# A change to a kernel

A Trainium2 kernel in raw Bass. Each change is traced through the code before it is run; then its result is given, and at the end why.

## The inputs

From the reference program:

~~~python
D_MODEL = 1024
BATCH = 1
SEQ = 256
DEPTH = 1
N_HEADS = 8
HEAD_DIM = D_MODEL // (2 * N_HEADS)
V_DIM = 2 * HEAD_DIM
ATT_QK_WIDTH = N_HEADS * 2 * HEAD_DIM
ATT_V_WIDTH = N_HEADS * V_DIM
ROPE_DIM = HEAD_DIM // 4
ROPE_THETA = 500000.0
Q_BLOCK = 128
POOL_WINDOWS = (2, 4, 8, 16)
N_POOL_GROUPS = 4
POOL_GROUP_IN = 128
POOL_WIDTH = N_POOL_GROUPS * POOL_GROUP_IN
POOL_GROUP_OUT = D_MODEL // N_POOL_GROUPS
N_BRANCHES = 2
D_FF = 4 * D_MODEL
IN_WIDTH = 2 * ATT_QK_WIDTH + ATT_V_WIDTH + POOL_WIDTH + N_BRANCHES * D_MODEL
RMS_EPS = 1e-6
MEM_LEN = 256
HEAD_DIM_2 = 64
NSA_HEADS = D_MODEL // 128
NSA_KV_HEADS = NSA_HEADS // 4
NSA_GROUP = NSA_HEADS // NSA_KV_HEADS
NSA_WIDTH = NSA_HEADS * HEAD_DIM_2
NSA_KV_WIDTH = NSA_KV_HEADS * HEAD_DIM_2
CMP_BLOCK = 32
CMP_STRIDE = 16
CMP_HIDDEN = 2 * HEAD_DIM_2
SLC_BLOCK = 64
N_SELECT = 8
WINDOW = 256
NSA_QBLOCK = SLC_BLOCK
GLA_HEADS = 4
GLA_DK = 64
GLA_DV = 128
GLA_KEY_WIDTH = GLA_HEADS * GLA_DK
GLA_GATE_RANK = 16
def setup_inputs(seed=0):
    out = dict(first_inputs(seed))
    for name, value in second_inputs(seed + 1).items():
        if name != "x":
            out[name + "_2"] = value
    return out
def setup_inputs(seed=0):
    import zlib
    import numpy as np
    out = dict(_drawn_inputs(seed))
    spreads = {}
    factors = {'lam_k1': 3.466,
     'lam_q2': 3.657,
     'subln_g': 5.096,
     'norm_mlp_g': 2.691,
     'ln_mix_g_2': 3.661,
     'nsa_gate_b_2': 5.892,
     'cmp_pos_k_2': 8.0,
     'gla_b_alpha_2': 3.26,
     'gla_norm_g_2': 8.0,
     'ln_x_g_2': 8.0,
     'ln_mem_g_2': 8.0,
     'ln_ffn_g_2': 13.692,
     'conv_b_2': 18.196,
     'ln_final_g_2': 7.948,
     'cmp_pos_v_2': 3.666}
    for name, (base, spread) in spreads.items():
        noise = np.random.default_rng([zlib.crc32(name.encode()), seed]).standard_normal(out[name].shape)
        drawn = base * np.exp(spread * noise) if base else spread * noise
        out[name] = __import__('jax').numpy.asarray(drawn.astype(out[name].dtype))
    for name, factor in factors.items():
        out[name] = (out[name] * factor).astype(out[name].dtype)
    return out
~~~

## The kernel

This version passes the check below. Parts that the changes do not touch are left out, as marked.

~~~python
import math
from contextlib import ExitStack
import numpy as np
import concourse.bass as bass
from concourse import mybir
F32 = mybir.dt.float32
I32 = mybir.dt.int32
ALU = mybir.AluOpType
ACT = mybir.ActivationFunctionType
AX = mybir.AxisListType.X
EPS = 1e-6
F32R = mybir.dt.float32r
NLOW = 4
NHIGH = 4
UNIT = 2048
ROPE_THETA = 500000.0
TWO_PI = 2.0 * math.pi
C1 = 6.28125
C2 = float(np.float32(np.round((TWO_PI - C1) * 2 ** 21) / 2 ** 21))
C3 = float(np.float32(TWO_PI - C1 - C2))
# ... lines 21 to 28 stand in the diff
_at = 0
for _name, _width in (("ident", 128), ("cm", 256), ("dist", 384), ("cdist", 30), ("cmask", 30), ("up", 128),
                      ("un", 128), ("reset", 256), ("freq", 8)):
    CONST[_name] = (_at, _width)
    _at += _width
NCONST = _at
NPOOL = 1536
def shape_constants():
    c = np.zeros((128, NCONST + NPOOL), np.float32)
# ... lines 38 to 55 left out
    put("reset", np.broadcast_to((np.arange(256) % 64 != 0), (128, 256)))
    put("freq", np.broadcast_to(np.float32(ROPE_THETA) ** (-np.arange(0, 16, 2, dtype=np.float32) / 16), (128, 8)))
    pool = np.zeros((128, 4, 3, 128), np.float64)
    for g, w in enumerate((2, 4, 8, 16)):
        for n, (so, to) in enumerate(((0, 0), (0, 128), (128, 128))):
# ... lines 61 to 64 left out
class Tok:
    def __init__(self, eng=None, sem=None, val=None):
        self.eng, self.sem, self.val, self.sig = eng, sem, val, False
class Prog:
    def __init__(self, nc, ctx):
# ... lines 70 to 72 left out
        self.sem = {e: ctx.enter_context(nc.semaphore("s_" + e)) for e in self.q}
# ... lines 74 to 78 left out
    def dma(self, eng, fns, after, sem):
        for fn in fns:
            self.dmas[sem] = self.dmas.get(sem, 0) + 16
            self.q[eng].append((fn, tuple(after), None, sem))
        return Tok(sem=sem, val=self.dmas[sem])
    def emit(self):
        for q in self.q.values():
            for _, after, _, _ in q:
                for t in after:
                    if t.sem is None:
# ... lines 89 to 96 left out
        def run(name):
            def body(eng):
                seen = {}
                for fn, after, t, dsem in self.q[name]:
                    need = {}
                    for a in after:
                        s = a.sem if a.sem is not None else self.sem[a.eng]
# ... lines 104 to 113 left out
                    elif t.sig:
                        ins.then_inc(self.sem[name], 1)
# ... lines 116 to 124 left out
        self.free = []
# ... lines 126 to 144 left out
    def take(self):
        b = self.b[self.n % len(self.b)]
        self.n += 1
        return b
def two_blocks(nc, A, out):
    ctx = ExitStack()
    with ctx:
        P = Prog(nc, ctx)
        def sb(name, *shape, dt=F32):
            return ctx.enter_context(nc.sbuf_tensor(name, list(shape), dt))
        def sem(name):
            return ctx.enter_context(nc.semaphore(name))
        def mm(o, l, r, start, stop, after=()):
            return P.put("pe", lambda: nc.tensor.matmul(o, l, r, start=start, stop=stop,
                                                        skip_group_check=True), after)
        def tr(o, i, after=()):
            n = i.shape[0]
            return P.put("pe", lambda: nc.tensor.transpose(o, i, ident[0:n, 0:n]), after)
        def act(o, i, f, after=(), bias=0.0, scale=1.0, acc=None):
# ... lines 164 to 166 left out
        def tt(o, a, b, op, after=()):
            return P.put("dve", lambda: nc.vector.tensor_tensor(o, a, b, op), after)
        def gtt(o, a, b, op, after=()):
# ... lines 170 to 174 left out
        def stt(o, a, s, b, op0, op1, after=()):
            return P.put("dve", lambda: nc.vector.scalar_tensor_tensor(o, a, s, b, op0, op1), after)
        def cp(o, a, after=()):
            return P.put("dve", lambda: nc.vector.tensor_copy(o, a), after)
        def acp(o, a, after=()):
            return act(o, a, ACT.Copy, after)
        def rmax(o, a, after=()):
            return P.put("dve", lambda: nc.vector.reduce_max(o, a, AX), after)
        def rsum(o, a, after=()):
            return P.put("dve", lambda: nc.vector.reduce_sum(o, a, AX), after)
        def recip(o, a, after=()):
            return P.put("dve", lambda: nc.vector.reciprocal(o, a), after)
        def load(eng, name, *pairs, after=()):
            e = {"sp": nc.sync, "act": nc.scalar, "pool": nc.gpsimd}[eng]
            return P.dma(eng, [(lambda d=d, s=s: e.dma_start(d, s)) for d, s in pairs], after, sem("l_" + name))
# ... lines 190 to 198 left out
        X = sb("X", 128, 2, 1024)
# ... lines 200 to 202 left out
        HT = Split(HTh[:], HTl[:], HTf[:])
# ... lines 204 to 206 left out
        psc = grow
        subg = sb("subg", 128, 128)
        glag = sb("glag", 128, 128)
        gateb = sb("gateb", 128, 24)
        lamv = sb("lamv", 128, 4, 64)
        wpool = sb("wpool", 128, 4, 256)
        walp = sb("walp", 16, 256)
        w2 = sb("w2", 128, 3, 64)
        VR = sb("VR", 128, 2, 128)
        VC = sb("VC", 128, 2, 88)
        posi = sb("posi", 128, 2, dt=I32)
# ... lines 218 to 238 left out
        PS = ctx.enter_context(nc.psum_tensor("PS", [128, 8, 512], F32))
        big = Banks([PS[:, i, :] for i in range(4)])
        scb = Banks([])
        scb.half = [Bank(PS[:, 4, :]), Bank(PS[:, 5, :])]
        scb.b = [Pair(scb.half, PS[:, 4:6, :])]
        tpb = Banks([PS[:, 6, :]])
        ob = Banks([PS[:, 7, :]])
        small = Banks([])
        small.b = [tpb.b[0], ob.b[0]]
        plan = []
        def v3(ap, K, n):
            return ap[:, 0:K * n].rearrange("p (k n) -> p k n", k=K)
        def block_of(w, k0, K, c0, n):
            return w[128 * k0:128 * (k0 + K), c0:c0 + n].rearrange("(k p) n -> p k n", p=128)
        def planned(key, w, k0, K, c0, n):
            plan.append((key, K, n, [(lambda a: v3(a, K, n), block_of(w, k0, K, c0, n))]))
        def plan_wide(key, w, c0, n=1024):
            for c in range(c0, c0 + n, 512):
                for k0 in range(0, w.shape[0] // 128, 4):
                    planned(key, w, k0, 4, c, 512)
        def plan_tall(key, w, c0, n):
            for c in range(c0, c0 + n, 256):
                planned(key, w, 0, 8, c, 256)
        def plan_rows(key, w):
            for k0 in range(0, w.shape[0] // 128, 2):
                planned(key, w, k0, 2, 0, 1024)
        w1, w2_ = A["w_in"][0], A["w_in_2"][0]
# ... lines 266 to 271 left out
        plan_wide("out", A["w_out"][0], 0)
        plan_tall("up", A["w_up"][0], 0, 4096)
        plan_rows("down", A["w_down"][0])
        plan_tall("kx", A["w_xkv_2"][0], 0, 512)
        plan_wide("vx", A["w_xkv_2"][0], 512, 512)
# ... lines 277 to 284 left out
        plan.append(("small", 8, 40, [(lambda a: v3(a, 8, 40)[:, :, 0:24], block_of(w2_, 0, 8, 1280, 24)),
                                      (lambda a: v3(a, 8, 40)[:, :, 24:40], block_of(w2_, 0, 8, 2840, 16))]))
        planned("w1k", A["cmp_w1_k_2"][0], 0, 16, 0, 128)
        planned("qkb", w2_, 0, 8, 1304, 256)
        planned("w1v", A["cmp_w1_v_2"][0], 0, 16, 0, 128)
        planned("qkb", w2_, 0, 8, 1560, 256)
        plan_wide("vb", w2_, 1816, 512)
        plan_wide("rb", w2_, 2328, 512)
        plan_tall("merge", w2_, 2856, 2048)
        for c in range(0, 1024, 512):
            planned("bn", A["w_branch_nsa_2"][0], 0, 4, c, 512)
            planned("bg", A["w_branch_gla_2"][0], 0, 4, c, 512)
        plan_wide("out2", A["w_out_2"][0], 0)
        plan_tall("xq", A["w_xq_2"][0], 0, 512)
        plan_wide("xo", A["w_xo_2"][0], 0)
        for j in range(11):
            planned("up2", A["w_up_2"][0], 0, 8, 256 * j, 256)
            planned("up2", A["w_up_2"][0], 0, 8, 2816 + 256 * j, 256)
        plan_rows("down2", A["w_down_2"][0])
        low_sem = [sem(f"low_s{i}") for i in range(NLOW)]
        loaded, ready, done = [], [], []
        state = {"ev": 0}
        def load_unit():
            m = len(loaded)
            key, K, n, pieces = plan[m]
            slot = low[m % NLOW][0]
            free = [done[m - NLOW]] if m >= NLOW else []
            loaded.append(P.dma("sp", [(lambda d=f(slot[:]), src=src: nc.sync.dma_start(d, src))
                                       for f, src in pieces], free, low_sem[m % NLOW]))
        def split_unit():
            m = len(ready)
            key, K, n, _ = plan[m]
            f, r = low[m % NLOW]
            h = high[m % NHIGH]
            free = [done[m - NHIGH]] if m >= NHIGH else []
# ... lines 320 to 326 stand in the diff
            m = len(done)
            while len(loaded) < min(len(plan), m + NLOW):
                load_unit()
            while upto is not None and len(ready) < min(len(plan), upto, m + NHIGH):
                split_unit()
        def take(key, skip=0):
            m = len(done) + skip
            assert plan[m][0] == key, (plan[m][0], key)
            while len(loaded) < min(len(plan), len(done) + NLOW):
                load_unit()
            while len(ready) < min(len(plan), m + 3, len(done) + NHIGH):
                split_unit()
            K, n = plan[m][1:3]
            return Split(v3(high[m % NHIGH][:], K, n), v3(low[m % NLOW][1][:], K, n),
                         v3(low[m % NLOW][0][:], K, n)), ready[m]
        def mm3(o, l, r, first, last, after=()):
            mm(o, l.hi, r.hi, first, False, after)
            mm(o, l.hi, r.lo, False, False)
            return mm(o, l.lo, r.hi, False, last)
        def split_psum(dst, src, after, free=()):
# ... lines 347 to 351 left out
        def evac(o, a, after, scale=None):
            state["ev"] ^= 1
            return acp(o, a, after) if state["ev"] else cp(o, a, after)
        def dep(after, k, i):
            return after(k, i) if callable(after) else after
        def wide(key, hT, after, fin, K=8, pool=None):
            bs = [(pool or big).take() for _ in range(2)]
            for k0 in range(0, K, 4):
                w, t = take(key)
                for i in range(2):
                    for k in range(4):
                        m = mm3(bs[i].ap, hT[:, k0 + k, i * 128:i * 128 + 128], w[:, k, :], k0 + k == 0,
                                k0 + k == K - 1, [*t, *dep(after, k0 + k, i), *(bs[i].free if k0 == 0 else [])])
                    if i == 1:
                        done.append(m)
                    if k0 == K - 4:
                        fin(i, bs[i], m)
                    yield
        def run_all(g):
            for _ in g:
                pass
        def turned(w, c, t, hT, o, b, K, after, n=256, width=128):
            for k in range(K):
                m = mm3(o, w[:, k, c:c + width], hT[:, k, 0:n], k == 0, k == K - 1,
                        [*t, *dep(after, k, None), *b.free])
            return m
        def tall(key, hT, after, fin, K=8, pool=None, nb=2):
            w, t = take(key)
            for m0 in range(0, nb, 2):
                b = (pool or big).take()
                for h in range(2):
                    m = turned(w, 128 * (m0 + h), t, hT, b.ap[:, 256 * h:256 * h + 256], b, K, after)
                    if h == 0:
                        yield
                if m0 + 2 >= nb:
                    done.append(m)
                fin(b, b.ap.rearrange("p (a n) -> p a n", a=2), m, m0)
                yield
        xd = A["x"][0].rearrange("(i p) d -> p i d", p=128)
        t_x0 = load("sp", "x0", (X[:, 0, :], xd[:, 0, :]))
        o_id = CONST["ident"][0]
        t_cst0 = load("act", "id", (cst[:, o_id:o_id + 128], A["shape_constants"][:, o_id:o_id + 128]))
        t_g0 = load("act", "g0", (VR[0:8, 0, :], A["norm_attn_g"][0].rearrange("(k p) -> k p", p=128)))
        t_x1_ = load("sp", "x1", (X[:, 1, :], xd[:, 1, :]))
        t_xi = [t_x0, t_x1_]
        load_unit()
        load_unit()
# ... lines 399 to 425 stand in the diff
        m1 = tr(b.ap[:, 0:8], VR[0:8, 0, :], [t_cst0, t_g0])
        t_vc0 = cp(VC[:, 0, 0:8], b.ap[:, 0:8], [m1])
        b.free = [t_vc0]
        def columns_of_rows():
            b = qbanks.take()
            tr(b.ap[:, 0:88], VR[0:88, 0, :], [t_vr, *b.free])
            m2 = tr(b.ap[:, 128:210], VR[0:82, 1, :])
            cp(VC[:, 0, 8:88], b.ap[:, 8:88], [m2])
            e = cp(VC[:, 1, 0:82], b.ap[:, 128:210])
            b.free = [e]
            return e
        G_ATT, G_MLP, G_MIX, G_X, G_MEM, G_FFN = (VC[:, 0, 8 * j:8 * j + 8] for j in range(6))
# ... lines 438 to 440 left out
        def rms_rows(x, i, xn, after, s0, junk=None, after2=()):
            a = act(xn if junk is None else junk, x, ACT.Square, [*after, *after2], acc=st[:, s0:s0 + 1])
            d = ts(st[:, s0 + 1:s0 + 2], st[:, s0:s0 + 1], 1.0 / 1024, EPS, ALU.mult, ALU.add, [a])
# ... lines 444 to 446 left out
        def turn(src, dst, n, i, gain, after, free, pool=None):
            out_t = []
            pool = pool or big
            for k0 in range(0, n, 4):
                b = pool.take()
                kk = min(4, n - k0)
                for k in range(kk):
                    m = tr(b.ap[:, 128 * k:128 * k + 128], src(k0 + k), [*after, *b.free, t_cst0] if k == 0 else [])
                v = b.ap[:, 0:128 * kk].rearrange("p (k n) -> p k n", k=kk)
                o = dst[:, k0:k0 + kk, i * 128:i * 128 + 128]
                if gain is not None:
                    e = tt(o.f, v, gain[:, k0:k0 + kk].unsqueeze(2).broadcast_to([128, kk, 128]), ALU.mult,
# ... lines 459 to 469 left out
        def norm_steps(x, halves, gain, dst, deps, free=(), nfree=()):
            P.put("act", lambda: nc.scalar.activation(eps[:, 1:2], eps[:, 0:1], ACT.Sqrt), [t_eps])
            for i in range(2):
# ... lines 473 to 476 left out
                d = ts(st[:, s0 + 2:s0 + 3], st[:, s0:s0 + 1], st[:, s0 + 1:s0 + 2], 1024.0 * EPS, ALU.add, ALU.add,
# ... lines 478 to 482 left out
                for k0 in (0, 4):
                    e = turn(lambda k: XN[:, i, 128 * (k + k0):128 * (k + k0) + 128], dst[:, k0:k0 + 4, :], 4, i,
                             gain[:, k0:k0 + 4], [d], free)
                    for k in range(k0, k0 + 4):
                        deps[i, k] = e
                    yield
        def norm_turn(x, halves, gain, dst, fill=None, ratio=1.0, **kw):
            deps = {}
            steps = norm_steps(x, halves, gain, dst, deps, **kw)
            weave(steps, fill if fill is not None else iter(()), ratio)
            return lambda k, i: deps[i, k] if i is not None else deps[0, k] + deps[1, k]
        def filler_part(g, n):
            for _ in range(n):
                next(g)
                yield
        def chain(*gens):
            for g in gens:
                yield from g
        def weave(main, fill, ratio, until=None):
            acc = 0.0
            for _ in main:
                if until is not None and until():
                    break
                acc += ratio
                while acc >= 1.0:
                    acc -= 1.0
                    next(fill, None)
            for _ in fill:
                pass
        Q = ar(0, 2, 1024)
        Kn = ar(2048, 2, 1024)
        QT = ar(4096, 8, 256)
        KT = ar(6144, 8, 256)
        V = ar(8192, 2, 1024)
        UP = ar(10240, 2, 512)
        DT = ar(11264, 4, 256)
# ... lines 519 to 531 stand in the diff
            t1, t2 = v[:, :, 0:8], v[:, :, 8:16]
            s = cs[:, i, 0, :].unsqueeze(1).broadcast_to([128, 16, 8])
            c = cs[:, i, 1, :].unsqueeze(1).broadcast_to([128, 16, 8])
            a = tt(rt[:, 0, 0], t1, s, ALU.mult, [*after, t_cs])
            b = tt(rt[:, 0, 1], t2, s, ALU.mult)
            c1 = tt(t1, t1, c, ALU.mult, [b])
            c2 = tt(t2, t2, c, ALU.mult)
            e1 = tt(t1, t1, rt[:, 0, 1], ALU.subtract, [c2])
            return [e1, tt(t2, t2, rt[:, 0, 0], ALU.add)]
        def project(key, dst, after, cc=0, K=8):
# ... lines 542 to 546 left out
            run_all(wide(key, HT, after, fin))
            return res
        def project_steps(key, dst, after, out_, n):
            for j in range(n):
# ... lines 551 to 555 left out
                yield from wide(key, HT, after, fin)
                out_.append(res)
        def rope_steps(buf, e, dst, out_):
            for i in range(2):
                r = rope(buf, i, [e[0][i], e[1][i]])
                yield
                out_.append(turn(lambda k: buf[:, i, 128 * k:128 * k + 128], dst, 8, i, None, r, [], pool=qbanks))
# ... lines 563 to 566 left out
        run_all(project_steps("q", Q, t_h, e_q, 2))
        t_vc = columns_of_rows()
        vc_ready.append(t_vc)
        d = cp(st[:, 8:10], posi[:], [t_pos, t_cst])
# ... lines 571 to 576 left out
        for j, sh in enumerate((0.0, 0.25)):
            a = ts(k[:, :, 8 * j:8 * j + 8], u[:, :, 8 * j:8 * j + 8], 1.0 / TWO_PI, sh, ALU.mult, ALU.add, after=[d])
        a = ts(k, k, MAGIC, -MAGIC, ALU.add, ALU.add, after=[a])
        a = stt(r, k, -C1, u, ALU.mult, ALU.add, after=[a])
        a = stt(r, k, -C2, r, ALU.mult, ALU.add, after=[a])
        d = stt(r, k, -C3, r, ALU.mult, ALU.add, after=[a])
        for j, add in enumerate((0.0, math.pi / 2)):
            a = ts(r[:, :, 8 * j:8 * j + 8], r[:, :, 8 * j:8 * j + 8], add, math.pi, ALU.add, ALU.min, after=[d])
# ... lines 585 to 588 left out
        d = tt(junk[:, 0, :], lamv[:, 0, :], lamv[:, 1, :], ALU.mult, [t_lam])
        d2 = tt(junk[:, 1, :], lamv[:, 2, :], lamv[:, 3, :], ALU.mult)
        d = rsum(lm[:, 0:2], junk[:, 0:2, :], [d2])
        a = act(lm[:, 2:4], lm[:, 0:2], ACT.Exp, [d])
        t_nlam = stt(lm[:, 4:5], lm[:, 3:4], -(0.8 - 0.6 * math.exp(0.0)), lm[:, 2:3], ALU.add, ALU.subtract, [a])
        nlam = lm[:, 4:5]
        weave(rope_steps(Q, e_q, QT, t_qT), project_steps("k", Kn, t_h, e_k, 2), 2.0)
        weave(rope_steps(Kn, e_k, KT, t_kT), project_steps("v", V, t_h, e_v, 2), 2.0)
# ... lines 597 to 608 left out
        wt_free = [[], []]
        e_a = {}
        def attn1(n):
# ... lines 612 to 615 left out
            S = wk(1024 * par, 4, 256)[:, :, 0:kend]
# ... lines 617 to 625 left out
            d = tt(S, sv, cm[:, 256 - kend:256].unsqueeze(1).broadcast_to([128, 4, kend]), ALU.add,
# ... lines 627 to 629 left out
            a = softmax_pairs(S, 4, 0.125, [d], o)
# ... lines 631 to 634 left out
            for hh in range(2):
                d1 = ts(S[:, hh, :], S[:, hh, :], r[:, hh:hh + 1], None, ALU.mult, after=[d])
            for hh in range(2):
                d = stt(S[:, hh, :], S[:, 2 + hh, :], r[:, 2 + hh:3 + hh], S[:, hh, :], ALU.mult, ALU.add,
# ... lines 639 to 641 left out
            for hh in range(2):
                for kt in range(nk):
                    j = hh * nk + kt
                    m = tr(b.ap[:, 128 * j:128 * j + 128], S[:, hh, 128 * kt:128 * kt + 128],
                           [d, *b.free] if j == 0 else [])
            wT = wk(2048 + 512 * par, 512)
            e = acp(wT[:, 0:256 * nk], b.ap[:, 0:256 * nk], [m, *wt_free[par]])
# ... lines 649 to 659 left out
            wt_free[par] = [m]
# ... lines 661 to 668 left out
        def staggered(make, count, hook=None):
            live = {}
            for n in range(count + 2):
                if n < count:
                    live[n] = make(n)
                    next(live[n], None)
                    yield
                if n - 1 in live:
                    next(live[n - 1], None)
# ... lines 678 to 684 left out
                if n - 1 in live:
                    next(live[n - 1], None)
# ... lines 687 to 691 left out
        def gates1():
            def fin(j):
                def f(i, b, m):
# ... lines 695 to 697 left out
                    d = ts(g, g, 0.5, 0.5, ALU.mult, ALU.add, after=[e])
# ... lines 699 to 702 left out
                    e_g[i, j] = gtt(gv, gv, subg[:].unsqueeze(1).broadcast_to([128, 4, 128]), ALU.mult, [d, t_bc])
                return f
            for j in (2, 3, 0, 1):
                yield from wide("gate", HT, t_h, fin(j), pool=gate_banks)
        def pool_out():
            for g2 in range(2):
                for i in range(2):
                    b = rest_banks.take()
                    for gg in range(2):
                        g = 2 * g2 + gg
                        m = mm(b.ap[:, 256 * gg:256 * gg + 256], DT[:, g, i * 128:i * 128 + 128], wpool[:, g, :],
                               True, True, [*e_d, *b.free, t_ws])
                    o = MG[:, i, 512 * g2:512 * g2 + 512]
                    e = tt(o, b.ap, psc[:, 512 * g2:512 * g2 + 512], ALU.mult, [m, t_bc, *t_kT[0], *t_kT[1]])
                    b.free = [e]
                    e_p2[i, g2] = gtt(o, o, GT[:, i, 1024 + 512 * g2:1536 + 512 * g2], ALU.mult,
                                      [e, e_g[i, 2 + g2]])
# ... lines 720 to 722 left out
        gate_banks.b, rest_banks.b = big.b[0:2], big.b[2:4]
        t_pm = load("pool", "pm", (AR[:, 2048:2048 + NPOOL], A["shape_constants"][:, NCONST:NCONST + NPOOL]),
                    after=[*t_kT[0], *t_kT[1]])
        e_d = []
        def pool_branch():
# ... lines 728 to 733 left out
            yield from wide("pool", HT, t_h, fin, pool=gate_banks)
# ... lines 735 to 744 left out
        e_m = {}
        t_mT = {}
        MT = ars(4096, 6144, 8, 256)
        def merge_rows(i):
            s8 = st[:, 64 + 16 * i:80 + 16 * i]
            P.put("act", lambda: nc.scalar.activation(eps[:, 1:2], eps[:, 0:1], ACT.Sqrt), [t_eps])
            d = ts(s8[:, 0:8], s8[:, 0:8], 1.0 / 128, EPS, ALU.mult, ALU.add, after=e_a[i])
# ... lines 752 to 755 left out
            for g2 in range(2):
                for h in range(4 * g2, 4 * g2 + 4):
                    hd = slice(128 * h, 128 * h + 128)
                    d = stt(AN[:, i, hd], AN[:, i, hd], s8[:, h:h + 1], GT[:, i, hd], ALU.mult, ALU.mult,
                            [a, e_g[i, g2]])
                hd = slice(512 * g2, 512 * g2 + 512)
                e_m[i, g2] = tt(MG[:, i, hd], MG[:, i, hd], AN[:, i, hd], ALU.add, [d, e_p2[i, g2]])
                yield
        def merge_turn(i):
            for g2 in range(2):
                e = turn(lambda k: MG[:, i, 128 * k + 512 * g2:128 * k + 512 * g2 + 128], MT[:, 4 * g2:4 * g2 + 4, :],
                         4, i, None, [e_m[i, g2]], wt_free[0] + wt_free[1])
                for k in range(4):
# ... lines 769 to 775 stand in the diff
            next(fill)
        weave(staggered(attn1, 8, hook1), fill, ATTN_RATIO)
        m1 = merge_rows(1)
        next(m1)
        run_all(merge_turn(0))
# ... lines 781 to 803 stand in the diff
        def raw_steps(x_e, gain, deps, nfree):
            for i in range(2):
                for j in range(2):
                    while (i, j) not in x_e:
                        yield
                    yield
                    e = turn(lambda k: X[:, i, 512 * j + 128 * k:512 * j + 128 * k + 128],
                             HT[:, 4 * j:4 * j + 4, :], 4, i, gain[:, 4 * j:4 * j + 4], [x_e[i, j]], [])
                    for k in range(4 * j, 4 * j + 4):
                        deps[i, k] = e
                    a = squares(i, j, [x_e[i, j], *nfree], 4 * i)
                s0 = 4 * i
                d = ts(st[:, s0 + 2:s0 + 3], st[:, s0:s0 + 1], st[:, s0 + 1:s0 + 2], 1024.0 * EPS, ALU.add, ALU.add,
                       [a])
                d = ts(st[:, s0 + 2:s0 + 3], st[:, s0 + 2:s0 + 3], 1.0 / 1024, None, ALU.mult, after=[d])
                deps["inv", i] = recip(st[:, 112 + i:113 + i], st[:, s0 + 2:s0 + 3], [d])
        def deps_of(deps):
            return lambda k, i: deps[i, k] if i is not None else deps[0, k] + deps[1, k]
        t_grow = load("pool", "grow", (grow[:], A["final_norm_g"].rearrange("(a n) -> a n", a=1)
# ... lines 823 to 829 stand in the diff
        ZT = ars(0, 8192, 32, 256)
        z_t = []
        def z_fin(j):
            def f(b, bv, m, m0):
                o = ZT[:, 2 * j:2 * j + 2, :]
                a = act(o.f, bv, ACT.Relu, [m, *all_mT, *t_x1])
                b.free = [a]
                z_t.append(split_f(o, [tt(o.f, o.f, o.f, ALU.mult, [a])]))
            return f
        for j in range(16):
            run_all(tall("up", HT, t_h2, z_fin(j)))
        def residual_rows(key, hT, ntile, z_of, out_, scale=None):
            bs = {(i, j): big.take() for i in range(2) for j in range(2)}
            def part(i, k0, w, t):
                for j in range(2):
                    b = bs[i, j]
                    for k in range(2):
                        kk = k0 + k
                        m = mm3(b.ap, hT[:, kk, i * 128:i * 128 + 128], w[:, k, 512 * j:512 * j + 512],
                                kk == 0, kk == ntile - 1, [*t, *z_of(kk), *(b.free if kk == 0 else [])])
                    b.last = m
                return m
            for k0 in range(0, ntile - 8, 2):
                w, t = take(key)
                part(0, k0, w, t)
                done.append(part(1, k0, w, t))
                yield
            us = [take(key, a) for a in range(4)]
            last = len(done) + 4
            for i in range(2):
                for q, (w, t) in enumerate(us):
                    m = part(i, ntile - 8 + 2 * q, w, t)
                    if i == 1:
                        done.append(m)
                    if q == 3:
                        for j in range(2):
                            b = bs[i, j]
                            xo = X[:, i, 512 * j:512 * j + 512]
                            if scale is None:
                                e = tt(xo, b.ap, xo, ALU.add, [b.last])
                            else:
                                c, e = scale[i]
                                e = stt(xo, b.ap, c, xo, ALU.mult, ALU.add, [b.last, e])
                            out_[i, j] = e
                            b.free = [e]
                    if i == 1:
                        ahead(last + TILE_AHEAD)
# ... lines 877 to 879 left out
        t_mem = load("pool", "mem", (MEM, A["mem_2"][0].rearrange("(i p) d -> p i d", p=128)), after=all_mT)
        t_mt = []
        def memory_turn():
            for i in range(2):
                d = rms_rows(MEM[:, i, :], i, MEM[:, i, :], [t_mem], 8 + 4 * i, junk=XN[:, i, :], after2=[n1["inv", 0], n1["inv", 1]])
                yield
                for k0 in (0, 4):
                    t_mt.extend(turn(lambda k: MEM[:, i, 128 * (k + k0):128 * (k + k0) + 128], MEMT[:, k0:k0 + 4, :],
                                     4, i, G_MEM[:, k0:k0 + 4], [d], all_m, pool=small))
                    yield
        x2_e = {}
        main = residual_rows("down", ZT, 32, lambda kk: [z_t[kk // 2]], x2_e,
                             scale=[(st[:, 112 + i:113 + i], n1["inv", i]) for i in range(2)])
        weave(main, memory_turn(), 0.5, until=lambda: (0, 1) in x2_e)
        def row_rms(i, after):
# ... lines 895 to 897 left out
            d = ts(st[:, s0 + 2:s0 + 3], st[:, s0:s0 + 1], st[:, s0 + 1:s0 + 2], 1024.0 * EPS, ALU.add, ALU.add, [a])
            d = recip(st[:, s0 + 2:s0 + 3], st[:, s0 + 2:s0 + 3], [d])
            return act(st[:, s0 + 3:s0 + 4], st[:, s0 + 2:s0 + 3], ACT.Sqrt, [d], scale=1024.0)
        def scaled_turn(i, a, gain, deps):
            d = ts(XN[:, i, :], X[:, i, :], st[:, 4 * i + 3:4 * i + 4], None, ALU.mult, after=[a])
            for k0 in (0, 4):
                e = turn(lambda k: XN[:, i, 128 * (k + k0):128 * (k + k0) + 128], HT[:, k0:k0 + 4, :], 4, i,
                         gain[:, k0:k0 + 4], [d], [], pool=small)
                for k in range(k0, k0 + 4):
# ... lines 907 to 909 left out
        def two_norms(i):
            P.put("act", lambda: nc.scalar.activation(eps[:, 1:2], eps[:, 0:1], ACT.Sqrt), [t_eps])
            a = row_rms(i, [[x2_e[i, j], *t_mt] for j in range(2)])
            yield
            for j in range(2):
                h = slice(512 * j, 512 * j + 512)
                xf_e[i, j] = stt(X[:, i, h], X[:, i, h], st[:, 4 * i + 3:4 * i + 4], grow[:, h], ALU.mult, ALU.mult,
# ... lines 917 to 941 left out
        def memory_steps():
# ... lines 943 to 952 left out
            for j in range(2):
                yield from tall("kx", MEMT, [*t_mt, *x2_e.values()], kx_fin(j), pool=xbanks)
# ... lines 955 to 964 left out
        t_h = deps_of(n2)
# ... lines 966 to 1024 left out
        b.free = [e]
# ... lines 1026 to 1032 left out
        b.free = [d]
# ... lines 1034 to 1039 left out
        b.free = [e_al]
# ... lines 1041 to 1047 left out
        def compress():
            for c in range(2):
                w, t = take(("w1k", "w1v")[c])
                b = gbanks.take()
                for j in range(16):
                    m = mm3(b.ap[0:30, 0:128], Z2[c][:, j, :], w[:, j, :], j == 0, j == 15,
                            [*t, t_z2[c], *b.free] if j == 0 else [])
                done.append(m)
                yield
                xn, y_ = HG[0:30, c, :], HY[0:30, c, :]
                e = cp(xn, b.ap[0:30, 0:128], [m, *t_x2])
                b.free = [e]
                d = tt(y_, xn, xn, ALU.mult, [e])
                d = ts(y_, y_, 0.044715, 1.0, ALU.mult, ALU.add, after=[d])
                d = tt(y_, y_, xn, ALU.mult, [d])
                a = act(y_, y_, ACT.Tanh, [d], scale=math.sqrt(2.0 / math.pi))
                d = ts(y_, y_, 0.5, 0.5, ALU.mult, ALU.add, after=[a])
                t_g = tt(xn, xn, y_, ALU.mult, [d])
                yield
                x_ = HC[:, c, :]
                b = small.take()
                m = tr(b.ap[:, 0:30], xn, [t_g, *b.free])
                t_g = cp(x_, b.ap[:, 0:30], [m])
                b.free = [t_g]
                yield
                b = gbanks.take()
                if c == 0:
                    m = mm(b.ap[:, 0:30], w2[:, 0:2, :].rearrange("p a d -> p (a d)"), x_, True, True,
                           [t_g, t_ws, *b.free])
                    e = cp(KC[0:64, 0, :], b.ap[0:64, 0:15], [m])
                    e = cp(KC[64:128, 0, :], b.ap[64:128, 15:30])
                else:
                    for h in range(2):
                        m = mm(b.ap[0:15, 64 * h:64 * h + 64], x_[:, 15 * h:15 * h + 15], w2[:, 2, :], True, True,
                               [t_g, t_ws, *b.free])
                    e = cp(VC2[0:15], b.ap[0:15, 0:128].rearrange("p (h d) -> p h d", h=2), [m])
                b.free = [e]
                t_c.append(e)
                yield
        e_qk = []
        def qk_fin(j):
            def f(b, bv, m, m0):
                e = evac((QB, KB)[j], bv, [m, *t_z])
                b.free = [e]
                e_qk.append(e)
            return f
        gbanks, mbanks = Banks([]), Banks([])
        gbanks.b, mbanks.b = big.b[0:2], big.b[2:4]
        e_og = []
        def gla():
            reset = const("reset")
            b = gbanks.take()
            for c in range(2):
                m = mm(b.ap[:, 256 * c:256 * c + 256], walp[:, 128 * c:128 * c + 128], AL[0:16, :], True, True,
                       [e_al, t_ws, *b.free])
            for c in range(2):
                d = ts(EB[:, c, :], b.ap[:, 256 * c:256 * c + 256], BA[:, c:c + 1], None, ALU.add, after=[m, t_vc, *t_z])
# ... lines 1105 to 1111 left out
            for c in range(2):
                d = P.put("dve", lambda c=c: nc.vector.tensor_tensor_scan(EB[:, c, :], reset, EN[:, c, :], 0.0,
                                                                           ALU.mult, ALU.add), [d])
            ev = EB[:].rearrange("p c (n t) -> p (c n) t", t=64)
            lv = EL[:].rearrange("p c (n t) -> p (c n) t", t=64)
            d = tt(lv, ev[:, :, 63:64].broadcast_to([128, 8, 64]), ev, ALU.subtract, [d])
# ... lines 1118 to 1137 left out
            for n in range(3):
# ... lines 1139 to 1143 left out
                for c in range(2):
                    for h in range(2):
# ... lines 1146 to 1150 left out
                        else:
                            d = stt(o, views[n][rr, c, :], EB[rr, c, 64 * n + 63:64 * n + 64], inc, ALU.mult,
                                    ALU.add, [m, d_s[n], *t_z])
# ... lines 1154 to 1158 left out
            for i in range(2):
# ... lines 1160 to 1166 left out
                for p in range(2):
                    d = tt(at[:, 2 * p:2 * p + 2, :], bb[p].ap[:, 0:256].rearrange("p (h n) -> p h n", h=2),
                           up.unsqueeze(1).broadcast_to([128, 2, 128]), ALU.min, [m])
                    bb[p].free = [d]
                d = tt(at, at, un.unsqueeze(1).broadcast_to([128, 4, 128]), ALU.max, [d])
                yield
                bb = (gbanks.take(), gbanks.take())
                for p in range(2):
# ... lines 1175 to 1179 left out
                    for half in range(2):
                        n = 2 * i + half
                        if n == 0:
                            continue
                        for q in range(2):
                            m = mm(bb[p].ap[64 * half:64 * half + 64, 128 * q:128 * q + 128],
# ... lines 1186 to 1197 left out
                d = ts(s4[:, 0:4], s4[:, 0:4], 1.0 / 128, EPS, ALU.mult, ALU.add, after=[d])
# ... lines 1199 to 1202 left out
                d = tt(og, og, s4[:, 0:4].unsqueeze(2).broadcast_to([128, 4, 128]), ALU.mult, [a])
                d = tt(og, og, glag[:].unsqueeze(1).broadcast_to([128, 4, 128]), ALU.mult, [d, t_bc])
                sf = sq.rearrange("p h d -> p (h d)")
                d1 = ts(sf, sf, 0.5, 0.5, ALU.mult, ALU.add, after=[a2])
                d1 = tt(rv, rv, sf, ALU.mult, [d1])
                d = tt(OG[:, i, :], OG[:, i, :], rv, ALU.mult, [d1, d])
                e_ao.append(d)
                yield
            for i in range(2):
                e_og.extend(turn(lambda k: OG[:, i, 128 * k:128 * k + 128], OGT, 4, i, None, [e_ao[i]], e_ao, pool=gbanks))
                yield
        e_ao = []
# ... lines 1215 to 1222 stand in the diff
                b.free = [e]
                res.append(e)
            yield from wide(key, HT, t_h, fin, pool=mbanks)
        e_mg = []
        def merges():
            def fin(j):
                def f(b, bv, m, m0):
                    o = MRG[:, 2 * j:2 * j + 2, :]
                    e = sig_part(o, bv, [m, t_memdone, *t_c])
                    b.free = [e]
                    e_mg.append(ts(o, o, 0.5, 0.5, ALU.mult, ALU.add, after=[e]))
                return f
            for j in range(8):
                yield from tall("merge", HT, t_h, fin(j), pool=mbanks)
# ... lines 1237 to 1241 left out
        wt_free = [[t_memdone], [t_memdone]]
        def nsa(n):
# ... lines 1244 to 1247 left out
            S = wk(1024 * par, 4, 256)
# ... lines 1249 to 1262 left out
            for v in range(2):
                slope = 2.0 ** -(4 * v + g + 1)
                dc = stt(pc[:, v, :], cdist[:, i, :], -slope, b2[v].ap[:, 0:15], ALU.mult,
                         ALU.add, [m2, *wk_free[par]])
                b2[v].free = [dc]
            for v in range(2):
                slope = 2.0 ** -(4 * v + g + 1)
                d = stt(S[:, 2 * v:2 * v + 2, 0:kend], dd.unsqueeze(1).broadcast_to([128, 2, kend]), -slope,
                        bv[:, v, :, 0:kend], ALU.mult, ALU.add, [m, *wk_free[par]])
            b.free = [d]
            o = 32 + 12 * par
            Sv = S[:, :, 0:kend]
# ... lines 1275 to 1295 left out
            for v in range(2):
                b = (tpb, ob)[v].take()
                for br in range(2):
                    for kt in range(nk):
                        j = br * nk + kt
                        m = tr(b.ap[:, 128 * j:128 * j + 128], S[:, 2 * v + br, 128 * kt:128 * kt + 128],
                               [d, *b.free] if j == 0 else [])
                wT = wk(2048 + 512 * v, 512)
                e = acp(wT[:, 0:256 * nk], b.ap[:, 0:256 * nk], [m, *wt_free[v]])
# ... lines 1305 to 1310 left out
            e = acp(cT[0:15], b.ap[0:15, 0:256].rearrange("p (v n) -> p v n", v=2), [m, *wt_free[0], *wt_free[1]])
# ... lines 1312 to 1314 left out
            for v in range(2):
# ... lines 1316 to 1328 left out
                wt_free[v] = [m]
# ... lines 1330 to 1334 left out
        def alternate(a, b, na, nb):
            while True:
                alive = False
                for gen, k in ((a, na), (b, nb)):
                    for _ in range(k):
                        try:
                            next(gen)
# ... lines 1342 to 1355 left out
        for half in range(2):
# ... lines 1357 to 1374 left out
        t_x3, t_h = list(x3_e.values()), deps_of(n3)
# ... lines 1376 to 1390 left out
        def xattn(h):
            par = h % 2
            S = wk(512 * par, 2, 256)
# ... lines 1394 to 1451 left out
        weave(residual_tiles("xo", OX, lambda k, i: [e_ox[k]], 4, x4_e), ffn_norm(), 1.0)
        t_h = deps_of(n4)
# ... lines 1454 to 1460 left out
        def ffn_tail():
            par, o, Y, bg, a = tails.pop(0)
# ... lines 1463 to 1466 left out
        for j in range(11):
            bu, bg = fbanks.take(), fbanks.take()
# ... lines 1469 to 1475 left out
            Y = wk(1024 * par + 512, 2, 256)
# ... lines 1477 to 1499 left out
        s_out = sem("s_out")
# ... lines 1501 to 1543 left out
~~~

## The check

Each version is built for the chip and then run in the instruction-level simulator with its race detector on. The run must end, and the outputs must be finite and agree with the reference within bounds. A version can fail by a data race, a semaphore race, a deadlock, NaN or inf, wrong values, a read of memory that it has not written, or a refusal by the build. The simulator fills memory that was never written with NaN and refuses most reads of bytes that still belong to an earlier tile. The race detector takes semaphore waits and drains, with what follows from them, as order. Queue order serves between TensorE's matmuls and transposes, except in the row-tile case below; on another engine it does not order a compute instruction's write after an earlier compute instruction's read, whatever the distance. It also counts as data races, when nothing orders them, two engines on one PSUM bank and 32-partition quadrant, reads included; two matmuls from different row tiles of one tiling mode into one bank and quadrant; and two Pool instructions in which different Q7 cores both read or both write the same 16 partitions, the cores being counted from each operand's start partition. A wait on an engine's compute instruction covers its earlier compute instructions. Most reads of SBUF or PSUM bytes last written under another tensor's name are refused, padding included.

## Change 1, to the kernel above

~~~diff
--- before.py
+++ after.py
@@ -21,8 +21,12 @@
 MAGIC = 12582912.0
 FAR = 1e34
 NSA_RATIO = 1.4
+FIRST = "---S-S-"
+OUT_RATIO = 2.0
+HOOK_AT = 5
+POOL_FIRST = (1,)
 TILE_AHEAD = 2
-POOL_SPLITS = ()
+POOL_SPLITS = ("vb", "rb", "merge", "qkb", "bn", "bg", "v", "pool")
 TWO_NORMS = "M0MM0M1M0M10MM1MM1MM"
 ATTN_RATIO = 1.0
 CONST = {}
@@ -320,7 +324,7 @@
             half = K * n // 2
             for o in (0, half):
                 a = acp(h[:, o:o + half], f[:, o:o + half], [loaded[m], *free])
-                d = (gtt if key in POOL_SPLITS else tt)(r[:, o:o + half], f[:, o:o + half], h[:, o:o + half],
+                d = (gtt if key in POOL_SPLITS or m in POOL_FIRST else tt)(r[:, o:o + half], f[:, o:o + half], h[:, o:o + half],
                                                         ALU.subtract, [a])
             ready.append([d])
         def ahead(upto=None):
@@ -399,27 +403,6 @@
         assert o_id == 0
         t_cst = load("sp", "cst", (cst[:, 128:NCONST], A["shape_constants"][:, 128:NCONST]))
         ahead()
-        def rows(v, k):
-            return v.rearrange("(k p) -> k p", p=128)
-        vr0 = [("norm_mlp_g", 8, 8), ("ln_mix_g_2", 16, 8), ("ln_x_g_2", 24, 8),
-               ("ln_mem_g_2", 32, 8), ("ln_ffn_g_2", 40, 8), ("conv_b_2", 48, 22), ("gla_b_alpha_2", 70, 2)]
-        pairs = [(VR[o:o + n, 0, :], rows(A[nm][0], n)) for nm, o, n in vr0]
-        pairs.append((VR[72:88, 0, :], A["cmp_pos_k_2"][0].rearrange("(j e) d -> j (e d)", e=2)))
-        for tap in range(3):
-            pairs.append((VR[22 * tap:22 * tap + 22, 1, :], rows(A["conv_w_2"][0, tap], 22)))
-        pairs.append((VR[66:82, 1, :], A["cmp_pos_v_2"][0].rearrange("(j e) d -> j (e d)", e=2)))
-        t_vr = load("pool", "vr", *pairs)
-        t_pos = P.dma("pool", [lambda: nc.gpsimd.dma_start(posi[:], A["positions"][0].rearrange("(i p) -> p i", p=128), allow_slow_non_contiguous=True)], [], sem("l_pos"))
-        t_lam = load("pool", "lam", *[(lamv[:, j, :], A[nm][0:1].broadcast_to([128, 64]))
-                                     for j, nm in enumerate(("lam_q1", "lam_k1", "lam_q2", "lam_k2"))])
-        t_bc = load("pool", "bc", (subg[:], A["subln_g"][0:1].broadcast_to([128, 128])),
-                    (glag[:], A["gla_norm_g_2"][0:1].broadcast_to([128, 128])),
-                    (gateb[:], A["nsa_gate_b_2"][0:1].broadcast_to([128, 24])),
-                    (psc[:], A["pool_scale"][0:1].broadcast_to([128, 1024])))
-        t_ws = load("pool", "ws", (wpool[:], A["w_pool"][0].rearrange("g c d -> c g d")),
-                    (walp[:], A["gla_w_alpha2_2"][0]),
-                    (w2[:, 0, :], A["cmp_w2_k_2"][0]), (w2[:, 1, :], A["cmp_w2_k_2"][0]),
-                    (w2[:, 2, :], A["cmp_w2_v_2"][0]))
         vc_ready = []
         t_eps = P.put("dve", lambda: nc.vector.memset(eps[:, 0:1], 1.0), ())
         b = tpb.take()
@@ -519,13 +502,33 @@
         GT = ar(12288, 2, 2048)
         cs = ar(16384, 2, 4, 8)
         rt = ar(16448, 2, 2, 16, 8)
+        def rows(v, k):
+            return v.rearrange("(k p) -> k p", p=128)
+        vr0 = [("norm_mlp_g", 8, 8), ("ln_mix_g_2", 16, 8), ("ln_x_g_2", 24, 8),
+               ("ln_mem_g_2", 32, 8), ("ln_ffn_g_2", 40, 8), ("conv_b_2", 48, 22), ("gla_b_alpha_2", 70, 2)]
+        pairs = [(VR[o:o + n, 0, :], rows(A[nm][0], n)) for nm, o, n in vr0]
+        pairs.append((VR[72:88, 0, :], A["cmp_pos_k_2"][0].rearrange("(j e) d -> j (e d)", e=2)))
+        for tap in range(3):
+            pairs.append((VR[22 * tap:22 * tap + 22, 1, :], rows(A["conv_w_2"][0, tap], 22)))
+        pairs.append((VR[66:82, 1, :], A["cmp_pos_v_2"][0].rearrange("(j e) d -> j (e d)", e=2)))
+        t_vr = load("pool", "vr", *pairs)
+        t_pos = P.dma("pool", [lambda: nc.gpsimd.dma_start(posi[:], A["positions"][0].rearrange("(i p) -> p i", p=128), allow_slow_non_contiguous=True)], [], sem("l_pos"))
+        t_lam = load("pool", "lam", *[(lamv[:, j, :], A[nm][0:1].broadcast_to([128, 64]))
+                                     for j, nm in enumerate(("lam_q1", "lam_k1", "lam_q2", "lam_k2"))])
+        t_bc = load("pool", "bc", (subg[:], A["subln_g"][0:1].broadcast_to([128, 128])),
+                    (glag[:], A["gla_norm_g_2"][0:1].broadcast_to([128, 128])),
+                    (gateb[:], A["nsa_gate_b_2"][0:1].broadcast_to([128, 24])),
+                    (psc[:], A["pool_scale"][0:1].broadcast_to([128, 1024])))
+        t_ws = load("pool", "ws", (wpool[:], A["w_pool"][0].rearrange("g c d -> c g d")),
+                    (walp[:], A["gla_w_alpha2_2"][0]),
+                    (w2[:, 0, :], A["cmp_w2_k_2"][0]), (w2[:, 1, :], A["cmp_w2_k_2"][0]),
+                    (w2[:, 2, :], A["cmp_w2_v_2"][0]))
         def first_split():
-            ahead(1)
-            yield
-            yield
-            yield
-            ahead(2)
-            yield
+            for c in FIRST:
+                if c == "S":
+                    ahead(len(ready) + 1)
+                else:
+                    yield
         t_h = norm_turn(X, [([t], [t]) for t in t_xi], G_ATT, HT, fill=first_split())
         def rope(buf, i, after):
             v = buf[:, i, :].rearrange("p (m d) -> p m d", d=64)
@@ -769,7 +772,7 @@
                     t_mT[4 * g2 + k, i] = e
                 yield
         def hook1(n):
-            if n == 5:
+            if n == HOOK_AT:
                 yield from merge_rows(0)
         fill = chain(pool_branch(), gates1(), pool_out())
         for _ in range(2):
@@ -781,23 +784,24 @@
         def residual_tiles(key, hT, after, K, out_):
             us = [take(key, a) for a in range(K // 2)]
             last = len(done) + len(us)
-            for i in range(2):
-                for j in range(2):
-                    b = big.take()
-                    for k0 in range(0, K, 4):
-                        w, t = us[(j * K + k0) // 4]
-                        for k in range(4):
-                            m = mm3(b.ap, hT[:, k0 + k, i * 128:i * 128 + 128], w[:, k, :], k0 + k == 0,
-                                    k0 + k == K - 1, [*t, *dep(after, k0 + k, i), *(b.free if k0 == 0 else [])])
-                        if i == 1:
-                            done.append(m)
-                        if k0 == K - 4:
-                            xo = X[:, i, 512 * j:512 * j + 512]
-                            out_[i, j] = e = tt(xo, b.ap, xo, ALU.add, [m])
-                            b.free = [e]
-                        if i == 1:
-                            ahead(last + TILE_AHEAD)
-                        yield
+            bs = {(i, j): big.take() for i in range(2) for j in range(2)}
+            steps = [(0, j, k0) for k0 in range(0, K, 4) for j in range(2)]
+            steps += [(1, j, k0) for j in range(2) for k0 in range(0, K, 4)]
+            for i, j, k0 in steps:
+                b = bs[i, j]
+                w, t = us[(j * K + k0) // 4]
+                for k in range(4):
+                    m = mm3(b.ap, hT[:, k0 + k, i * 128:i * 128 + 128], w[:, k, :], k0 + k == 0,
+                            k0 + k == K - 1, [*t, *dep(after, k0 + k, i), *(b.free if k0 == 0 else [])])
+                if i == 1:
+                    done.append(m)
+                if k0 == K - 4:
+                    xo = X[:, i, 512 * j:512 * j + 512]
+                    out_[i, j] = e = tt(xo, b.ap, xo, ALU.add, [m])
+                    b.free = [e]
+                if i == 1:
+                    ahead(last + TILE_AHEAD)
+                yield
         def squares(i, j, after, s0):
             return act(XN[:, i, 512 * j:512 * j + 512], X[:, i, 512 * j:512 * j + 512], ACT.Square, after,
                        acc=st[:, s0 + j:s0 + j + 1])
@@ -823,7 +827,7 @@
                                       .broadcast_to([128, 1024])), after=[e_p2[i, j] for i in range(2) for j in range(2)])
         x1_e, n1 = {}, {}
         weave(residual_tiles("out", MT, lambda k, i: t_mT[k, i], 8, x1_e),
-              chain(m1, merge_turn(1), raw_steps(x1_e, G_MLP, n1, [])), 1.0)
+              chain(m1, merge_turn(1), raw_steps(x1_e, G_MLP, n1, [])), OUT_RATIO)
         t_x1, t_h2 = list(x1_e.values()), deps_of(n1)
         all_m = list(e_m.values())
         all_mT = [t for v in t_mT.values() for t in v]
@@ -1215,8 +1219,15 @@
         MRGtmp = [XN[:, 1, 512 * i:512 * i + 512].rearrange("p (h d) -> p h d", h=4) for i in range(2)]
         e_vb, e_rb = [], []
         lin = gla()
+        comp = compress()
+        next(comp)
+        ahead(len(done) + 2)
         next(lin)
-        weave(compress(), chain(*[tall("qkb", HT, t_h, qk_fin(j), pool=mbanks) for j in range(2)]), 0.5)
+        qk = chain(*[tall("qkb", HT, t_h, qk_fin(j), pool=mbanks) for j in range(2)])
+        for c in "cqccqccqccq":
+            next(comp if c == "c" else qk, None)
+        run_all(comp)
+        run_all(qk)
         def rows_to(key, dst, res):
             def fin(i, b, m):
                 e = evac(dst[:, i, 0:512], b.ap, [m])
~~~

### Trace

**Step 1. The hunks.**
- Constants: adds `FIRST`, `OUT_RATIO = 2.0`, `HOOK_AT = 5`, `POOL_FIRST = (1,)`, and fills `POOL_SPLITS`.
- `split_unit`: the subtract into `r` goes to Pool for the named keys and for unit 1.
- The Pool DMA block (`t_vr`, `t_pos`, `t_lam`, `t_bc`, `t_ws`) moves down, after `rt = ar(...)`.
- `first_split` now follows the string `FIRST`.
- `hook1` reads `HOOK_AT`.
- `residual_tiles` takes four `big` banks at once and reorders its steps.
- The "out" weave runs at ratio 2.0 instead of 1.0.
- - `compress` and the two `qkb` units are interleaved by the string `"cqccqccqccq"`.

**Step 2. Is the Pool split ordered and legal?** `acp(h..., f..., [loaded[m], *free])` waits for the load and for `done[m - NHIGH]`. The subtract waits for `[a]`. Its operands `f`, `h`, `r` come from `low` and `high`, which lie in SBUF, so no PSUM operand reaches GpSimd. `NLOW = NHIGH = 4`, so the earlier PE reader of slot `r` is `done[m-4]`, which `a` already awaited. `ready.append([d])` names the second half's subtract, whose wait covers the first. The refill of `f` waits for `done`, whose matmuls waited for `ready`. Every operand covers partitions from the slots' start, so each Q7 core stays on its own sixteen. The ordering closes. The body of `gtt` and its handling of the `r` dtype are left out.

**Step 3. Can Pool's queue now hang?** DMAs such as `pm` sit in the same queue as splits. Each `after` holds tokens that already exist when the entry is appended, so every wait points backwards in emission order. `pm` waits for `t_kT`, whose transposes needed only splits queued earlier. No cycle appears.

**Step 4. Does the moved load block lose a writer?** Between the old and new places, the executed printed lines use `t_cst0` and `t_g0` for `VR[0:8, 0, :]`, loaded on the act queue. `columns_of_rows` uses `t_vr` only when called, after `run_all(project_steps("q", ...))`, which is after the new place. `t_pos`, `t_lam`, `t_bc` and `t_ws` are likewise first used later. The comprehension variables do not leak. This closes on the printed lines.

**Step 5. `FIRST` and `HOOK_AT`.** `"---S-S-"` gives three yields, `ahead(1)`, a yield, `ahead(2)`, a yield. `weave` drains the filler at its end, so both units are split. `HOOK_AT` is 5, as before.

**Step 6. Unit indices in `residual_tiles`, K = 8.** The steps are (0,0,0), (0,1,0), (0,0,4), (0,1,4), (1,0,0), (1,0,4), (1,1,0), (1,1,4). The units are `(j*8 + k0)//4` = 0, 2, 1, 3, then 0, 1, 2, 3. `plan_wide` orders columns outermost and k0 within, so the units match. `done` is appended only for i = 1, in the order 0, 1, 2, 3. The indices are right.

**Step 7. Banks in `residual_tiles`.** Could a filler take a bank that holds a partial sum? `bs = {(i, j): big.take() ...}` takes all four banks of `big`, say s, s+1, s+2, s+3 for (0,0), (0,1), (1,0), (1,1). The next `big.take()` gives `self.b[self.n % len(self.b)]`, which is s again. `take` itself does not wait; a user must use `b.free`.

The filler is `chain(m1, merge_turn(1), raw_steps(...))`. `merge_turn` calls `turn(..., 4, i, None, [e_m[i, g2]], wt_free[0] + wt_free[1])` with no `pool`, and `turn` does `pool = pool or big`. So it draws from the same four banks.

**Step 8. The first trips by hand.** `next(m1)` ran once beforehand. By the printed yields, that was the g2 = 0 part.
- Main trip 1: (0,0,0) puts k = 0..3 into bank s, starting the sum. It yields.
- Two filler steps: `m1` does g2 = 1 and yields; then `m1` ends and `merge_turn(1)` runs g2 = 0. `turn` takes bank s. Its first transpose waits for `*b.free`, which is still the token from before the residual, since `b.free = [e]` is set only at `k0 == K - 4`. Four transposes write columns 0..511 of bank s, over the partial sum. An evacuation then reads `v = b.ap[:, 0:512]`.
- Main trip 2: (0,1,0) begins bank s+1. The filler's `merge_turn(1)` g2 = 1 takes bank s+1 and overwrites it too. `raw_steps` then yields in its `while`.
- Main trip 3: (0,0,4) writes bank s. Its waits are `*t`, `t_mT[4+k, 0]`, and `b.free if k0 == 0 else []`, which is empty.

**Step 9. Does anything order trip 3 behind the evacuation?** `*t` is unit 1's split, issued when `us` was taken, before the evacuation. `t_mT[4..7, 0]` came from `run_all(merge_turn(0))`, earlier still. PE queue order puts the matmul behind the transposes but not behind the reader, which runs on another engine. `ahead` issues splits only for i = 1, and no new token reaches trip 3. So a PE write and an evacuation read of one bank, in the same quadrants, are unordered. The Trainium skill's PSUM page says that such a pair must be guarded by semaphore per bank and quadrant, and that the hardware does not arbitrate. Trip 4, (0,1,4) into s+1, likewise finds its earlier sum overwritten.

**Step 10. Could a left-out yield in `merge_rows` rescue it?** Lines 752 to 755 are unseen. With one more yield, both turns fall after trip 2, taking s and s+1, and trip 3 collides directly. To miss both banks, the first turn would have to come after trip 3 with the second after trip 4, so `m1` would need about five filler steps left; the printed loop has two yields in total. The old code took one bank per (i, j) as it was reached, so at ratio 1.0 `merge_turn`'s first turn drew the next bank in the rotation, beside the sum and not under it.

**Step 11. The values as well.** The sum over k = 0..3 of (0,0) is destroyed by the transposes, so `X[:, 0, 0:512]` would be wrong even without the timing hazard.

**Step 12. The `compress` interleave.** `comp` has run once, so `w1k` is in `done`. In `"cqccqccqccq"`, the second q appends the first `qkb` before the fifth `comp` step takes `w1v`, and the third q takes the second `qkb` after that. The assertions hold. `next(lin)` takes `gbanks` while `comp` holds one without its evacuation issued; whether it takes a second before yielding is in left-out lines.

**Step 13. Weighing.** The collision in bank s occurs in the "out" stage, on the printed emission order, with no wait between reader and writer. Wrong values follow from the same lost sums but would be judged only at the outputs. The forecast is a data race on a PSUM bank, reported first.

Verdict before the run: it fails with a data race (chance of passing: 5 in 100).

### Result

The version failed with a data race.

~~~text
PsumBankConflict: PSUM bank conflict (core 0): PE WRITE(PS) and the earlier DVE READ(PS) both use PSUM bank 2, partitions 0-31, and nothing orders them: the earlier instruction is DVE instruction #230 and engine PE is only synchronized with DVE instructions through #229.
Prior Instruction I-6969 : DVE TensorTensor wait:S[s_act]>=112 out=[dt.float32r@AR_r_54_set+6272:[[18432, 128], [256, 4], [1, 128]]] in=[dt.float32@PS_set+1024:[[4096, 128], [1, 512]], dt.float32r@AR_r_54_set+4224:[[18432, 128], [256, 4], [1, 128]]] op=AluOpType.subtract  update:S[s_dve]++1
Current Instruction I-846 :  PE Matmult out=[dt.float32@PS_set+1024:[[4096, 128], [1, 512]]] in=[dt.float32r@high3_set:[[2048, 128], [1, 512]], dt.float32r@AR_r_54_set+5120:[[18432, 128], [1, 128]]] start_tensor_calc=False stop_tensor_calc=False tile_size=(128, 128) tile_position=(0, 0) 
~~~

## Trying a fix

Steps 8 and 9 found it, with s = 2: DVE #230 reads bank 2 for the low half at 6272 (6144 + 128) in `merge_turn(1)`; the PE matmul is trip 3, weights at 5120, k = 4. `merge_turn` needs banks outside `big`; `small` shares their `free` lists.

~~~diff
--- before.py
+++ after.py
@@ -768,5 +768,5 @@
             for g2 in range(2):
                 e = turn(lambda k: MG[:, i, 128 * k + 512 * g2:128 * k + 512 * g2 + 128], MT[:, 4 * g2:4 * g2 + 4, :],
-                         4, i, None, [e_m[i, g2]], wt_free[0] + wt_free[1])
+                         4, i, None, [e_m[i, g2]], wt_free[0] + wt_free[1], pool=small)
                 for k in range(4):
                     t_mT[4 * g2 + k, i] = e
~~~

`merge_turn` now draws banks 6 and 7, so the open sums keep theirs. The next takes from `big` are those of `raw_steps`, in the order s to s+3, each after its `x_e` exists and `free` is set. The stage "xo" closes each sum within one step. The risks are the left-out filler of "out2" and the left-out part of `gla` before its first yield; both are likely harmless, so a pass is expected. Chance of passing: 85 in 100.

The patched version passed the check.

The pass confirms that moving the turn out of `big` cures the fault in the simulator; the patched version was not run on a chip. `OUT_RATIO` and the reordered steps stay. Both `merge_turn` calls now share two banks instead of four. `raw_steps` still draws from `big`, safely, since each turn follows its tile's `x_e`. The forecast's "out2" and `gla` remarks were guesses at left-out lines.

## Why change 1 failed

PSUM must be guarded by bank and quadrant, as the Trainium skill's PSUM page states. A helper's `b.free` protects a bank only once its sum has ended. Before the change a tile's bank was taken only when reached, so the turn drew the next bank in the rotation. The fault is real on a chip: the partial sum is overwritten whatever the timing, and if the two accesses meet, the collision is not arbitrated and raises an error.

The trace in hindsight. Steps 7 to 9 decided it, and for bank s they hold. Step 8's place for the turn, after trip 1, rests on the left-out lines of `merge_rows`; the message fits either place that step 10 allows. The overwritten sum in bank s+1 and step 11's wrong values follow from the code but were not reported by the run; the patched version has neither, since its merge turns use `small`. The pass also settles, for the simulator, the doubts on the Pool splits, the moved loads and the order of step 12's `gbanks` takes, since those lines stay in the patched version.

To carry over. When a bank of a rotating pool holds a sum open across yields, check that no interleaved helper can be dealt that bank before the sum has ended; taking several banks up front brings the rotation back to it sooner. A `b.free` set only when a sum ends does not guard one still open.
